# A change to a kernel

A Trainium2 kernel in raw Bass. Each change is traced through the code before it is run; then its result is given, and at the end why.

## The inputs

From the reference program:

~~~python
D_MODEL = 1024
BATCH = 1
SEQ = 512
DEPTH = 1
DEC_BATCH = 1
DEC_SEQ = 1024
PAST_LEN = 128
GRID_W = 64
HEAD_DIM = 64
N_Q_HEADS = 8
N_KV_HEADS = 2
Q_PER_KV = N_Q_HEADS // N_KV_HEADS
ATTN_WIDTH = N_Q_HEADS * HEAD_DIM
KV_WIDTH = N_KV_HEADS * HEAD_DIM
POOL_WINDOWS = (2, 4, 8, 16)
N_POOL_GROUPS = len(POOL_WINDOWS)
POOL_WIDTH = D_MODEL - ATTN_WIDTH
POOL_GROUP_DIM = POOL_WIDTH // N_POOL_GROUPS
MIX_WIDTH = ATTN_WIDTH + POOL_WIDTH
IN_WIDTH = ATTN_WIDTH + 2 * KV_WIDTH + POOL_WIDTH
D_FF = 4 * D_MODEL
Q_BLOCK = 128
ROPE_THETA = 10000.0
EPS = 1e-6
kernel_name = "hymba_attn_pool_encoder"
_drawn_inputs = setup_inputs
def setup_inputs(seed: int = 0) -> dict:
    key = jax.random.key(seed)
    ks = jax.random.split(key, 13)
    f32 = jnp.float32
    def nrm(k, shape, scale):
        return jax.random.normal(k, shape, f32) * scale
    return {
        "x_prompt": nrm(ks[0], (BATCH, SEQ, D_MODEL), 1.0),
        "x_sample": nrm(ks[1], (DEC_BATCH, DEC_SEQ, D_MODEL), 1.0),
        "norm1_g": 1.0 + nrm(ks[2], (DEPTH, D_MODEL), 0.05),
        "w_in": nrm(ks[3], (DEPTH, D_MODEL, IN_WIDTH), D_MODEL ** -0.5),
        "q_norm_g": 1.0 + nrm(ks[4], (DEPTH, HEAD_DIM), 0.05),
        "k_norm_g": 1.0 + nrm(ks[5], (DEPTH, HEAD_DIM), 0.05),
        "w_pool": nrm(ks[6], (DEPTH, N_POOL_GROUPS, POOL_GROUP_DIM, POOL_GROUP_DIM), POOL_GROUP_DIM ** -0.5),
        "pool_scale": 1.0 + nrm(ks[7], (DEPTH, POOL_WIDTH), 0.1),
        "w_out": nrm(ks[8], (DEPTH, MIX_WIDTH, D_MODEL), MIX_WIDTH ** -0.5),
        "norm2_g": 1.0 + nrm(ks[9], (DEPTH, D_MODEL), 0.05),
        "w_up": nrm(ks[10], (DEPTH, D_MODEL, D_FF), D_MODEL ** -0.5),
        "w_down": nrm(ks[11], (DEPTH, D_FF, D_MODEL), D_FF ** -0.5),
    }
def setup_inputs(seed=0):
    import zlib
    import numpy as np
    out = dict(_drawn_inputs(seed))
    spreads = {}
    factors = {'q_norm_g': 8.0, 'k_norm_g': 8.0}
    for name, (base, spread) in spreads.items():
        noise = np.random.default_rng([zlib.crc32(name.encode()), seed]).standard_normal(out[name].shape)
        drawn = base * np.exp(spread * noise) if base else spread * noise
        out[name] = __import__('jax').numpy.asarray(drawn.astype(out[name].dtype))
    for name, factor in factors.items():
        out[name] = (out[name] * factor).astype(out[name].dtype)
    return out
~~~

## The kernel

This version passes the check below. Parts that the changes do not touch are left out, as marked.

~~~python
from contextlib import ExitStack
import numpy as np
import concourse.bass as bass
from concourse import mybir
ALU = mybir.AluOpType
ACT = mybir.ActivationFunctionType
AX = mybir.AxisListType
F32 = mybir.dt.float32
F32R = mybir.dt.float32r
P = 128
D = 1024
KT = D // P
HEAD = 64
NQ, NKV = 8, 2
# ... lines 15 to 18 left out
GROUPS = 4
# ... lines 20 to 36 left out
WINDOW_STEPS = 2 * sum(g + 2 for g in range(GROUPS))
# ... lines 38 to 44 left out
def hybrid_layer(nc, x, g1, w_in, gqk, w_pool, pool_scale, w_out, g2, w_up, w_down,
                 ident_d, rope_d, edge_d, y):
    with ExitStack() as ctx:
        def sem(name):
            return ctx.enter_context(nc.semaphore(name))
        def at(name, off, shape, dt=F32):
# ... lines 51 to 78 left out
        R = X + 24576 + 4 * GROUPS * UPW
# ... lines 80 to 82 left out
        S = R + 43008
# ... lines 84 to 103 left out
        woraw = at("woraw", S + 98304, [KT, D])
        wp_raw = at("wp_raw", S + 131072, [GROUPS, P])
        wqhi = at("wqhi", R, [GROUPS, D], F32R)
        wqlo = at("wqlo", R + 16384, [GROUPS, D], F32R)
# ... lines 108 to 121 left out
        SLOTS = 7
# ... lines 123 to 180 left out
        mexp_set = sem("mexp_set")
        ssx_done = sem("ssx_done")
        msx_done = sem("msx_done")
        rsx_done = sem("rsx_done")
        xs_done = sem("xs_done")
        xT_done = sem("xT_done")
        hT_hi = sem("hT_hi")
        hT_lo = sem("hT_lo")
        qkv_done = sem("qkv_done")
        u_done = sem("u_done")
        u_saved = sem("u_saved")
        qk_copied = sem("qk_copied")
        qk_squared = sem("qk_squared")
        v_hi = sem("v_hi")
        v_lo = sem("v_lo")
        qk_summed = sem("qk_summed")
        msqk_done = sem("msqk_done")
        rsqk_done = sem("rsqk_done")
        qn_done = sem("qn_done")
        qg_done = sem("qg_done")
        cos_done = sem("cos_done")
        sin_done = sem("sin_done")
        rope_done = sem("rope_done")
        qkT_done = sem("qkT_done")
        qkT_saved = sem("qkT_saved")
        win_step = sem("win_step")
        win_done = sem("win_done")
        win_edge = sem("win_edge")
        k_hi = sem("k_hi")
        k_lo = sem("k_lo")
        k_dup = [sem("k_dup0"), sem("k_dup1")]
        vg_done = sem("vg_done")
        q_hi = sem("q_hi")
        q_lo = [sem("q_lo_prompt"), sem("q_lo_sample")]
        s_done = sem("s_done")
        max_done = sem("max_done")
        exp_done = sem("exp_done")
        inv_done = sem("inv_done")
        norm_done = sem("norm_done")
        pT_done = sem("pT_done")
        pT_hi = sem("pT_hi")
        pT_lo = sem("pT_lo")
        pv_done = sem("pv_done")
        o_copied = sem("o_copied")
        o_moved = [sem("o_moved0"), sem("o_moved1")]
        o_saved = sem("o_saved")
        wp_in = sem("wp_in")
        wp_hi = sem("wp_hi")
        wp_lo = sem("wp_lo")
# ... lines 230 to 236 stand in the diff
        wf_moved = sem("wf_moved")
        wo_in = [sem("wo_in0"), sem("wo_in1")]
        wo_hi = sem("wo_hi")
        wo_lo = sem("wo_lo")
        g2_in = sem("g2_in")
        x2_in = [sem(f"x2_in{i}") for i in range(2)]
        c_hi = sem("c_hi")
        c_lo = sem("c_lo")
        out_done = sem("out_done")
        x2_done = sem("x2_done")
        x2_stored = [sem(f"x2_stored{i}") for i in range(2)]
        ss2_done = sem("ss2_done")
        ms2_done = sem("ms2_done")
        rs2_done = sem("rs2_done")
        xs2_done = sem("xs2_done")
        xT2_done = sem("xT2_done")
        h2_hi = sem("h2_hi")
        h2_b11 = sem("h2_b11")
        h2_sum = sem("h2_sum")
        h2_lo = sem("h2_lo")
        h2_stored = [sem(f"h2_stored{q}") for q in range(QT_TILES)]
        h2_in = [sem(f"h2_in{o}") for o in range(7)]
        wu_in = sem("wu_in")
        wu_sum = sem("wu_sum")
        wu_hi = sem("wu_hi")
        wu_lo = sem("wu_lo")
        up_done = sem("up_done")
        u_sum = sem("u_sum")
        u_copied = sem("u_copied")
        relu_done = sem("relu_done")
        raw_done = sem("raw_done")
        hid_sum = sem("hid_sum")
        h_out = [sem(f"h_out{i}") for i in range(3)]
        wd_in = sem("wd_in")
        wd_sum = sem("wd_sum")
        wd_hi = sem("wd_hi")
        wd_lo = sem("wd_lo")
        h_in = [sem(f"h_in{i}") for i in range(3)]
        hid_hi = sem("hid_hi")
        hid_lo = sem("hid_lo")
        y_in = [sem(f"y_in{u}") for u in range(UNITS)]
        down_done = sem("down_done")
        acc_done = sem("acc_done")
        y_out = sem("y_out")
        FIRST = 1
        block = ctx.enter_context(nc.Block())
        STEPS, GRP = 8, 4
        class Seq:
            def __init__(self, n):
# ... lines 286 to 295 left out
            def group(self, pair, idx, u):
                return self.job(pair, idx) * GRP + u
# ... lines 298 to 304 left out
        OUTS = NQ + 2 * NQ
# ... lines 306 to 317 left out
        def scored_in(s, pair, idx, k):
# ... lines 319 to 321 left out
            return later and (*later, (k // 2 + 3) % GRP)
# ... lines 323 to 327 left out
        def exped_in(s, pair, idx, k):
# ... lines 329 to 331 left out
            return later and (*later, (k // 2 + 2) % GRP)
# ... lines 333 to 365 left out
        QUARTERS = ((0, 0), (0, 0), (1, 0), (1, 1), (1, 1), (1, 0), (0, 1))
# ... lines 367 to 387 left out
        def wd_turn(n, o):
            return SLOTS * n + WD_ORDER.index(o) + 1
        def part_of(o):
            return next((i, p.index(o)) for i, p in enumerate(PARTS) if o in p)
# ... lines 392 to 401 left out
        def _(sp):
# ... lines 403 to 446 left out
            sp.wait_ge(win_step, WINDOW_STEPS // 2)
            sp.dma_start(wp_raw[:], w_pool.rearrange("g c e -> c g e")).then_inc(wp_in, 16)
            sp.dma_start(woraw[:, 0:4], wo[:, 4:]).then_inc(wo_in[0], 16)
# ... lines 450 to 462 left out
            for idx in range(4):
                if idx == 2:
                    sp.wait_ge(s_done, seqs[1].group(NQ // 2, 0, 0))
                    sp.dma_start(woraw[:, 4:], wo[:, 0:4]).then_inc(wo_in[1], 16)
                if idx == 3:
# ... lines 468 to 471 left out
                    sp.dma_start(wolo[:, 0:3].bitcast(F32), wqlo[:, 0:3].bitcast(F32)).then_inc(wf_moved, 16)
                move_out(seqs[1], NQ // 2 - 1, idx, idx % 2)
            sp.wait_ge(wf_lo, 4)
            sp.dma_start(wolo[:, 3:4].bitcast(F32), wqlo[:, 3:4].bitcast(F32)).then_inc(wf_moved, 16)
# ... lines 476 to 586 left out
            for u in range(UNITS):
                for half, h in ((0, 0), (1, 1), (1, 0), (0, 1)):
                    done = max(o for o in range(SLOTS) if QUARTERS[o] == (half, h))
                    sp.wait_ge(acc_done, SLOTS * (UNITS * (DOWNS - 1) + u + 1) + done + 1)
# ... lines 591 to 600 left out
        def _(pe):
# ... lines 602 to 725 left out
            def scores(s, pair, idx, u):
                g = s.group(pair, idx, u)
                half = u // 2 if s.n == 0 else 0
                if u % (GRP // s.halves) == 0:
                    pe.wait_ge(q_lo[s.n], s.out(pair, idx, half) - NQ * s.n + 1)
                pe.wait_ge(k_dup[s.n], 64)
                if not isinstance(g, int) or g >= 2:
                    pe.wait_ge(exp_done, g - 1)
                kv = pair_kv(pair)
                for h in range(2):
                    qt = u if s.n else 2 * (u % 2) + h
                    key0 = h * 512 * s.n
                    out = ps[:, 2 * (u % 2) + h]
                    q = Qs[:, 2 * s.parity(pair, idx) + half, qt * P:(qt + 1) * P]
                    pe.matmul(out, q, KA[s.n][:, bass.ds(kv, 1), key0:key0 + 512].rearrange("p a c -> p (a c)"),
                              start=True, stop=False)
                    mm = pe.matmul(out, q, KB[s.n][:, bass.ds(kv, 1), key0:key0 + 512].rearrange("p a c -> p (a c)"),
                                   start=False, stop=True)
                mm.then_inc(s_done, 1)
            def transpose_p(s, pair, idx, k):
                half = s.half_of(idx, k) if s.n == 0 else 0
                if k % s.kts == 0:
                    pe.wait_ge(norm_done, s.group(pair, idx, (half + 1) * GRP // s.halves))
                if k < 2 and not (s.n == 0 and pair == 0):
                    pe.wait_ge(pT_lo, s.turn(pair, idx, k) - 1)
                for qt in range(4):
                    u, c0 = (qt, 0) if s.n else (2 * half + qt // 2, (qt % 2) * 512)
                    c0 += (k % s.kts) * P
                    mm = pe.transpose(ps[:, 4 + k % 3, qt * P:(qt + 1) * P],
                                      prob[s.parity(pair, idx)][:, u, c0:c0 + P], ident[:])
                mm.then_inc(pT_done, 1)
            def values(s, pair, idx, k):
                kt = k % s.kts
                if kt == 0:
                    n = s.out(pair, idx, s.half_of(idx, k) if s.n == 0 else 0)
                    if not isinstance(n, int) or n > 0:
                        pe.wait_ge(o_copied, n)
                if s.n and idx == 0 and k % 4 == 0:
                    pe.wait_ge(vg_done, 2 * pair + 1 + k // 4)
                pe.wait_ge(pT_lo, s.turn(pair, idx, k) + 1)
                v = Vg[:, kt] if s.n else V[:, kt, pair_kv(pair)]
                pe.matmul(ps[:, 7], v, pThi[:, k % 4], start=(kt == 0), stop=False)
                pe.matmul(ps[:, 7], v, pTlo[:, k % 4], start=False, stop=(kt == s.kts - 1)
                          ).then_inc(pv_done, 1)
            def turn_wp():
                pe.wait_ge(wp_in, 16)
                pe.wait_ge(exp_done, GROUPS_ALL - 1)
                for g in range(GROUPS):
                    mm = pe.transpose(ps[:, 0, g * P:(g + 1) * P], wp_raw[:, g], ident[:])
                mm.then_inc(wp_turned, 1)
# ... lines 776 to 782 stand in the diff
                    pe.wait_ge(wf_lo, g - 1)
                for h in range(2):
                    c = slice(h * 512, h * 512 + 512)
                    mm = three(ps[:, 2 * (g % 2) + h], wphi[:, g], wplo[:, g], wqhi[:, g, c], wqlo[:, g, c], True, True)
                mm.then_inc(folded, 1)
            FOLDS = ((2, 7), (3, 0), (3, 3), (3, 5))
            def attend(s, pair, last=False):
                for idx in range(s.per):
                    for k in range(STEPS):
                        if transposed_in(s, pair, idx, k):
                            transpose_p(*transposed_in(s, pair, idx, k))
                        ends = (k + 1) % s.kts == 0
                        if ends:
                            values(s, pair, idx, k)
                        if scored_in(s, pair, idx, k):
                            scores(*scored_in(s, pair, idx, k))
                        if not ends:
                            values(s, pair, idx, k)
                        if last and (idx, k) == (2, 3):
                            turn_wp()
                        if last and (idx, k) in FOLDS:
                            fold(FOLDS.index((idx, k)))
            def first_scores(u):
                if u == 0:
                    pe.wait_ge(qk_copied, FIRST + TT - 1)
                    pe.wait_ge(v_lo, FIRST + TT - 1)
                if u == 1:
                    pe.wait_ge(qk_copied, FIRST + TT)
                    pe.wait_ge(v_lo, FIRST + TT)
                scores(seqs[0], 0, 0, u)
            def warm(n):
                for _ in range(n):
                    pe.matmul(ps[:, 4], zeros[:, 0:P], zeros[:], start=True, stop=True)
            pe.wait_ge(warm_set, 1)
            warm(7)
            pe.wait_ge(ident_in, 16)
            pe.wait_ge(g1_in, 16)
            pe.transpose(psw[:, 3072:3072 + KT], g1r[0:KT], ident[0:KT, 0:KT]).then_inc(g1_turned, 1)
            warm(7)
            first_block()
            for n in range(1, NB - 1):
                project_block(n, False)
            project_block(NB - 1, True)
            scores(seqs[0], 1, 0, 0)
            pe.wait_ge(u_saved, FIRST + TT // 2)
            pe.wait_ge(qkT_saved, FIRST + TT)
            transpose_p(seqs[0], 0, 0, 0)
            scores(seqs[0], 1, 0, 1)
            transpose_p(seqs[0], 0, 0, 1)
# ... lines 832 to 940 left out
        def _(act):
# ... lines 942 to 984 left out
            def split_k(seg, kv):
                c0, n = SEQS[seg]
                act.wait_ge(qkT_saved, FIRST + (c0 + n) // P)
                act.wait_ge(win_step, WINDOW_STEPS // 2)
                a = kv * 64
                copy(KA[seg][a:a + 64, kv], QT[a:a + 64, 4, c0:c0 + n]).then_inc(k_hi, 1)
            def split_q(s, pair, idx, unit):
# ... lines 992 to 994 left out
                if not isinstance(j, int) or j >= 2:
                    act.wait_ge(s_done, GRP * (j - 1))
# ... lines 997 to 1052 left out
                        split_k(0, 0)
                        split_k(0, 1)
                        for unit in range(2):
                            split_q(seqs[0], 0, 0, unit)
                    if last and i == 3:
                        act.wait_ge(u_done, FIRST + TT // 2 - 1)
                        exps(seqs[0], 0, 0, 0)
                        split_q(seqs[0], 1, 0, 0)
                        exps(seqs[0], 0, 0, 1)
                    if i % 2:
                        save_qkT(t - 1)
                    if last and i == 3:
                        split_q(seqs[0], 1, 0, 1)
                        exps(seqs[0], 0, 0, 2)
                        exps(seqs[0], 0, 0, 3)
                    if i % 2:
                        save_u_columns(n, i)
                        save_qkT(t)
            first_pair()
            for n in range(NB - 1):
                project_block(n, False)
            project_block(NB - 1, True)
            def split_p(s, pair, idx, k):
                act.wait_ge(pT_done, s.turn(pair, idx, k) + 1)
                copy(pThi[:, k % 4], ps[:, 4 + k % 3]).then_inc(pT_hi, 1)
            def copy_out(s, pair, idx, half):
                n = s.out(pair, idx, half * (s.n == 0))
                last = s.kts * (half + 1) if s.n == 0 else STEPS
                act.wait_ge(pv_done, s.turn(pair, idx, last))
                if not isinstance(n, int) or n >= 2:
                    act.wait_ge(o_saved, n - 1)
                copy(o_full[:, half], ps[:, 7]).then_inc(o_copied, 1)
            def split_wp():
                act.wait_ge(wp_scaled, 1)
                copy(wphi[:], wpT[:]).then_inc(wp_hi, 1)
            def split_folded(g):
                act.wait_ge(folded, g + 1)
                copy(wohi[:, g], psw[:, g % 2 * 1024:g % 2 * 1024 + 1024]).then_inc(wf_hi, 1)
            def split_c(p):
                t, i = ORDER[p], p % 2
                if p == 0:
                    act.wait_ge(pT_done, LAST * STEPS)
                    act.wait_ge(win_step, WINDOW_STEPS)
                if p >= 2:
                    act.wait_ge(out_done, p - 1)
                copy(chi[i][:, 0:4], att_tile(t))
                copy(chi[i][:, 4:], pool_tile(t)).then_inc(c_hi, 1)
            def attend(s, pair, last=False):
                for idx in range(s.per):
# ... lines 1102 to 1113 stand in the diff
                            copy_out(s, pair, idx, s.half_of(idx, k))
                        if exped_in(s, pair, idx, k):
# ... lines 1116 to 1121 stand in the diff
            split_p(seqs[0], 0, 0, 0)
            split_q(seqs[0], 2, 0, 1)
            split_p(seqs[0], 0, 0, 1)
            exps(seqs[0], 1, 0, 1)
            for pair in range(NQ // 2):
                attend(seqs[0], pair)
            with act.Fori(0, NQ // 2 - 1) as pair:
                attend(seqs[1], pair)
            attend(seqs[1], NQ // 2 - 1, True)
            def square_x2(p):
                act.wait_ge(x2_done, p + 1)
                if p:
                    act.wait_ge(ms2_done, p)
                    act.wait_ge(ss2_done, p)
                act.activation(junk2[:], x2in[:, p % 2], ACT.Square, scale=D ** -0.5, accum_out=ssx[:]
                               ).then_inc(ss2_done, 1)
            def hi_h2(p):
                q = p // 2
                if p % 2 == 0:
                    act.wait_ge(xT2_done, p + 1)
                    if q == 0:
                        act.wait_ge(wo_lo, 4)
                        act.wait_ge(wf_moved, 2 * 16)
                    if q == 2:
                        act.wait_ge(h2_stored[0], 32)
                    if q == QT_TILES:
                        act.wait_ge(c_lo, 6)
                        act.wait_ge(h2_stored[1], 16)
                    copy(h2_half(q, 0, 0), h2_bank(q, 0)).then_inc(h2_hi, 1)
                    copy(h2_half(q, 1, 0), h2_bank(q, 1)).then_inc(h2_hi, 1)
                    act.wait_ge(h2_lo, SLOTS * q + 1)
                    copy(h2_full(q, 5), h2_bank(q, 0)).then_inc(h2_b11, 1)
                    return
                act.wait_ge(xT2_done, p + 1)
                if q == QT_TILES:
                    act.wait_ge(h2_stored[2], 32)
                for o in LATE_HALVES[:-1]:
                    act.wait_ge(h2_sum, 4 * q + max(2, LATE_SUMS.index(o) + 1))
                    copy(h2_half(q, o, 0), h2_full(q, o)).then_inc(h2_hi, 1)
                copy(h2_half(q, 6, 0), h2_bank(q, 3)).then_inc(h2_hi, 1)
            def hi_wu(w, o):
                if not (isinstance(w, int) and w == 0):
                    act.wait_ge(up_done, 2 * SLOTS * (w - 1) + o + 1)
                if o in (0, 1, 5):
                    act.wait_ge(wu_in, 16 * w + 16)
                else:
                    act.wait_ge(wu_sum, 4 * w + {4: 1, 2: 2, 3: 3, 6: 4}[o])
                src = {0: wuraw[:, 0, 0:4], 1: wuraw[:, 0, 4:8], 2: wu_s2[:], 3: wuraw[:, 1, 0:4],
                       4: wu_s1[:], 5: wuraw[:, 1, 4:8], 6: wuraw[:, 0, 4:8]}[o]
# ... lines 1171 to 1271 left out
            split_c(1)
            act.wait_ge(o_saved, OUTS)
            square_x2(0)
            for p in range(1, TT):
                if p + 1 < TT:
                    split_c(p + 1)
# ... lines 1278 to 1315 left out
        def _(dve):
# ... lines 1317 to 1319 left out
            def minus(out, a, b):
                return dve.tensor_tensor(out, a, b.bitcast(F32), ALU.subtract)
# ... lines 1322 to 1325 left out
            def split_hT(t, i):
# ... lines 1327 to 1330 left out
                minus(hTlo[i // 2][:, :, c0:c0 + P], psw[:, 0:D].rearrange("p (k c) -> p k c", k=KT),
                      hThi[i // 2][:, :, c0:c0 + P]).then_inc(hT_lo, 1)
            def split_wi(k):
                dve.wait_ge(wi_hi, k + 1)
                dve.scalar_tensor_tensor(wilo[:, k, 0:QKVW], wraw[:, k, 0:QKVW], g1c[:, k:k + 1],
                                         wihi[:, k, 0:QKVW].bitcast(F32), ALU.mult, ALU.subtract).then_inc(wi_lo, 1)
            def split_wi_u(k):
                dve.wait_ge(wi_u_hi, k + 1)
                dve.scalar_tensor_tensor(wilo[:, k, QKVW:], wraw[:, k, QKVW:], g1c[:, k:k + 1],
                                         wihi[:, k, QKVW:].bitcast(F32), ALU.mult, ALU.subtract).then_inc(wi_u_lo, 1)
# ... lines 1341 to 1355 left out
            def split_k(seg, kv):
# ... lines 1357 to 1359 left out
                minus(KB[seg][a:a + 64, kv], QT[a:a + 64, 4, c0:c0 + n], KA[seg][a:a + 64, kv]
                      ).then_inc(k_lo, 1)
            def split_q(pair, unit):
# ... lines 1363 to 1365 left out
                minus(Qs[b:b + 64, slot], QT[a:a + 64, pair, 0:SEQ_P], Qs[a:a + 64, slot]).then_inc(q_lo[0], 1)
# ... lines 1367 to 1375 left out
            def split_v(t, bank):
                dve.wait_ge(v_hi, t + 1)
                minus(V[:, bass.ds(t, 1), :, HEAD:].rearrange("p a v d -> p (a v) d"),
# ... lines 1379 to 1413 left out
                gain_qk(0)
                sum_squares(1)
                split_hT(2, 2)
                scale_x(3, 1)
                rotate(0, 0)
                scale_qk(1)
                gain_qk(1)
                split_hT(3, 3)
                rotate(1, 1)
                scale_x(4, 0)
            def project_block(n, last):
                for i in range(2 if isinstance(n, int) and n == 0 else 0, 4):
                    t = n * 4 + i
                    split_v(t, 1 if last and i == 2 else 3)
                    sum_squares(t)
                    if not (last and i >= 2):
                        split_hT(t + 2, (i + 2) % 4)
                    if not (last and i >= 1):
                        scale_x(t + 3, (i + 3) % 2)
                    if last and i == 1:
                        split_k(0, 0)
                        split_k(0, 1)
                        split_q(0, 0)
                        split_q(0, 1)
                    if last and i == 3:
                        maxes(seqs[0], 0, 0, 0)
                    scale_qk(t)
                    gain_qk(t)
                    if last and i == 3:
                        maxes(seqs[0], 0, 0, 1)
                    rotate(t, i)
            first_pair()
            for n in range(NB - 1):
                project_block(n, False)
            project_block(NB - 1, True)
            def group_values(pair, part):
                k0, k1 = part * 4, part * 4 + 4
                t0 = SEQS[1][0] // P
                dve.tensor_copy(Vg[:, k0:k1], V[:, t0 + k0:t0 + k1, bass.ds(pair_kv(pair), 1), :]
                                .rearrange("p t a d -> p t (a d)").bitcast(F32)).then_inc(vg_done, 1)
            def split_p(s, pair, idx, k):
                dve.wait_ge(pT_hi, s.turn(pair, idx, k) + 1)
                minus(pTlo[:, k % 4], ps[:, 4 + k % 3], pThi[:, k % 4]).then_inc(pT_lo, 1)
            def scale_wp():
                dve.wait_ge(wp_turned, 1)
                dve.wait_ge(pool_in, 2 * 16)
                dve.wait_ge(vg_done, NQ)
                dve.tensor_tensor(wpT[:], ps[:, 0].rearrange("p (g c) -> p g c", g=GROUPS),
                                  pscale[:].unsqueeze(2).to_broadcast([P, GROUPS, P]), ALU.mult).then_inc(wp_scaled, 1)
# ... lines 1463 to 1471 stand in the diff
            def split_wo(k):
                dve.wait_ge(wo_hi, k + 1)
                minus(wolo[:, k + 4], woraw[:, k + 4], wohi[:, k + 4]).then_inc(wo_lo, 1)
            def split_c(p):
                t, i = ORDER[p], p % 2
                dve.wait_ge(c_hi, p + 1)
                minus(clo[i][:, 0:4], att_tile(t), chi[i][:, 0:4])
                minus(clo[i][:, 4:], pool_tile(t), chi[i][:, 4:]).then_inc(c_lo, 1)
            def attend(s, pair, last=False):
                for idx in range(s.per):
                    for k in range(STEPS):
                        if s.n == 0 and pair < 2 and k == 4:
# ... lines 1484 to 1499 stand in the diff
                            dve.wait_ge(pv_done, s.turn(pair, 0, 0))
                            group_values(pair, 1)
                        if s.n and idx == 3 and k == 6 and not last:
                            dve.wait_ge(pv_done, s.turn(pair, 3, 4))
                            group_values(pair + 1, 0)
                        if transposed_in(s, pair, idx, k):
# ... lines 1506 to 1511 stand in the diff
                                if q_split and q_split[0].n == 0:
                                    split_q(q_split[1], q_split[3])
            split_q(1, 0)
            inverses(seqs[0], 0, 0, 0)
            maxes(seqs[0], 0, 0, 2)
            split_q(1, 1)
            inverses(seqs[0], 0, 0, 1)
            maxes(seqs[0], 0, 0, 3)
            inverses(seqs[0], 0, 0, 2)
            maxes(seqs[0], 1, 0, 0)
            inverses(seqs[0], 0, 0, 3)
            split_q(2, 0)
            split_p(seqs[0], 0, 0, 0)
            inverses(seqs[0], 1, 0, 0)
            split_q(2, 1)
            maxes(seqs[0], 1, 0, 1)
            split_p(seqs[0], 0, 0, 1)
            maxes(seqs[0], 1, 0, 2)
            for pair in range(NQ // 2):
                attend(seqs[0], pair)
            with dve.Fori(0, NQ // 2 - 1) as pair:
                attend(seqs[1], pair)
            attend(seqs[1], NQ // 2 - 1, True)
            def residual(p):
                i = p % 2
                dve.wait_ge(out_done, p + 1)
                dve.wait_ge(x2_in[i], 16 * (p // 2) + 16)
                dve.tensor_tensor(x2in[:, i], x2in[:, i], psw[:, i * 1024:(i + 1) * 1024], ALU.add
                                  ).then_inc(x2_done, 1)
            def scale_x2(p):
                dve.wait_ge(rs2_done, p + 1)
                if p:
                    dve.wait_ge(xT2_done, p)
                dve.scalar_tensor_tensor(xs2[:], x2in[:, p % 2], rsx[:, 0:1], g2b[:], ALU.mult, ALU.mult
                                         ).then_inc(xs2_done, 1)
            def lo_h2(p):
                q = p // 2
                if p % 2 == 0:
                    for n, (o, b) in enumerate(((0, 0), (1, 1))):
                        dve.wait_ge(h2_hi, SLOTS * q + n + 1)
                        minus(h2_half(q, o, 1), h2_bank(q, b), h2_half(q, o, 0)).then_inc(h2_lo, 1)
                    return
                if q == QT_TILES:
                    dve.wait_ge(h2_stored[2], 32)
                raw = {o: h2_full(q, o) for o in (2, 3, 4, 5)}
                dve.wait_ge(xT2_done, p + 1)
                dve.wait_ge(h2_b11, q + 1)
                dve.tensor_tensor(raw[4], h2_bank(q, 2), raw[5], ALU.subtract).then_inc(h2_sum, 1)
                dve.wait_ge(h2_sum, 4 * q + 1)
                dve.tensor_tensor(raw[2], h2_bank(q, 3), raw[4], ALU.subtract).then_inc(h2_sum, 1)
                dve.wait_ge(h2_sum, 4 * q + 2)
                dve.tensor_tensor(raw[3], raw[2], raw[5], ALU.subtract).then_inc(h2_sum, 1)
                dve.wait_ge(h2_sum, 4 * q + 3)
                dve.tensor_tensor(raw[5], h2_bank(q, 1), raw[2], ALU.subtract).then_inc(h2_sum, 1)
                dve.wait_ge(h2_sum, 4 * q + 4)
                for n, o in enumerate(LATE_HALVES):
                    dve.wait_ge(h2_hi, SLOTS * q + 3 + n)
                    minus(h2_half(q, o, 1), h2_bank(q, 3) if o == 6 else raw[o], h2_half(q, o, 0)).then_inc(h2_lo, 1)
            dve.wait_ge(pv_done, seqs[1].turn(NQ // 2, 0, 0))
            a11, a12, a21, a22 = (wuraw[:, f, 4 * k:4 * k + 4] for f, k in ((0, 0), (0, 1), (1, 0), (1, 1)))
            def sum_wu(w, k):
# ... lines 1573 to 1582 left out
                out, a, b, op = ((wu_s1[:], a21, a22, ALU.add), (wu_s2[:], wu_s1[:], a11, ALU.subtract),
                                 (a21, a11, a21, ALU.subtract), (a12, a12, wu_s2[:], ALU.subtract))[k]
                dve.tensor_tensor(out, a, b, op).then_inc(wu_sum, 1)
            def lo_wu(w, o):
# ... lines 1587 to 1590 left out
                minus(wulo[o][:], src, wuhi[o][:]).then_inc(wu_lo, 1)
            for k in range(4):
                split_wo(k)
            split_c(1)
# ... lines 1595 to 1597 left out
            for p in range(1, TT):
                if p + 1 < TT:
                    split_c(p + 1)
# ... lines 1601 to 1621 left out
            def sum_hid(s, k):
# ... lines 1623 to 1627 left out
                o, x1, x2, op = ((4, h12[:], out_slot(5), ALU.add), (3, out_slot(0), h12[:], ALU.subtract),
                                 (2, out_slot(4), out_slot(0), ALU.subtract),
                                 (6, out_slot(1), out_slot(2), ALU.subtract))[k]
# ... lines 1631 to 1667 left out
            def sum_wd(k):
# ... lines 1669 to 1676 left out
                out, a, b, op = ((b12, b22, b12, ALU.subtract), (wd_t2[0][:], b12, b11, ALU.add),
                                 (b21, b21, wd_t2[0][:], ALU.subtract), (b11, b22, wd_t2[0][:], ALU.subtract))[k]
                dve.tensor_tensor(out, a, b, op).then_inc(wd_sum, 1)
            def lo_wd(n, z, o):
# ... lines 1681 to 1685 left out
                minus(wdlo[z][o][:], src, wdhi[z][o][:]).then_inc(wd_lo, 1)
            def lo_part(m, i):
                dve.wait_ge(hid_hi, 3 * m + i + 1)
                minus(hidlo[i][:], hin[i][:], hidhi[i][:]).then_inc(hid_lo, 1)
# ... lines 1690 to 1747 left out
        def _(pool):
# ... lines 1749 to 1755 left out
            def rsqrt_mean(out, tmp, total, eps, started, done, n):
                pool.tensor_tensor(tmp, total, eps, ALU.add).then_inc(started, 1)
                pool.wait_ge(started, n + 1)
                pool.tensor_tensor(out, tmp, mexp[:, 0:tmp.shape[1]], ALU.pow).then_inc(done, 1)
# ... lines 1760 to 1773 left out
            def window_step(k):
# ... lines 1775 to 1794 left out
                pool.tensor_tensor(up[:, g, c0:c0 + n], sums, up[:, g, c0:c0 + n], ALU.subtract
# ... lines 1796 to 1801 left out
                        norm_x(t + 3)
                    pool.wait_ge(qk_summed, FIRST + t + 1)
                    pool.wait_ge(qn_done, FIRST + t)
                    rsqrt_mean(rsqk[:], msqk[:], ssqk[:], epsqk[:], msqk_done, rsqk_done, FIRST + t)
                    if opens:
                        norm_x(t + 3)
                    pool.wait_ge(qg_done, t + 1)
                    pool.wait_ge(rope_in[i % 2], 16 * (t // 2) + 16)
                    pool.wait_ge(rope_done, FIRST + t)
                    q4 = qn[:].rearrange("p h (a s f) -> p h a s f", a=2, s=2)
                    o4 = qsin[:].rearrange("p h (a s f) -> p h a s f", a=2, s=2)
                    sn = rope[:, i % 2, 1].rearrange("p (a s f) -> p a s f", a=2, s=2)
                    for to in range(2):
                        ins = pool.tensor_tensor(o4[:, :, :, to], q4[:, :, :, 1 - to],
                                                 sn[:, :, to].unsqueeze(1).to_broadcast([P, NQK, 2, HEAD // 4]),
                                                 ALU.mult)
                    ins.then_inc(sin_done, 1)
                    if n == 1 and i % 2:
                        pool.wait_ge(u_saved, FIRST + SEQ_P // 256)
                        pool.wait_ge(pool_in, 2 * 16)
                        for k in range(i // 2 * 7, i // 2 * 7 + 7):
                            window_step(k)
            for n in range(NB - 1):
                project_block(n, False)
            project_block(NB - 1, True)
            assert len(steps) == WINDOW_STEPS
            done = WINDOW_STEPS // 2
            def normalize(s, pair, idx, u):
                b = s.parity(pair, idx)
                pool.wait_ge(inv_done, s.group(pair, idx, u) + 1)
                for h in range(s.tiles):
                    p = prob[b][:, u, h * s.len:(h + 1) * s.len]
                    q = u * s.tiles + h
                    ins = pool.tensor_scalar(p, p, rinv[:, b, q:q + 1], 1.0, ALU.mult, ALU.mult)
                ins.then_inc(norm_done, 1)
            def split_q(s, pair, idx, normalized):
                a, b = idx % 2 * 64, (1 - idx % 2) * 64
                c0, m = s.start + idx // 2 * 512, s.out(pair, idx, 0) - NQ + 1
                pool.wait_ge(norm_done, normalized)
                if done:
                    pool.wait_ge(win_step, done)
                pool.wait_ge(q_hi, NQ + m)
                pool.tensor_tensor(Qs[b:b + 64, 2 * (idx % 2)], QT[a:a + 64, pair, c0:c0 + 512],
                                   Qs[a:a + 64, 2 * (idx % 2)].bitcast(F32), ALU.subtract).then_inc(q_lo[1], 1)
                pool.wait_ge(q_lo[1], m)
            def add_out(n, normalized):
                half = n % 2
                pair, c0 = (n // 2, 0) if n < NQ else ((n - NQ) // 4, SEQS[1][0] + (n - NQ) % 4 // 2 * 512)
                a = half * 64
# ... lines 1851 to 1858 stand in the diff
                pool.wait_ge(o_moved[half], 16 * (n // 2 + 1))
                pool.tensor_tensor(att_out(a, pair, c0),
                                   o_full[a:a + 64, half].rearrange("p (s c) -> p s c", s=2),
                                   o_part[a:a + 64].rearrange("p (s c) -> p s c", s=2), ALU.add).then_inc(o_saved, 1)
                pool.wait_ge(o_saved, n + 1)
            def round_wq(g):
                pool.wait_ge(wo_in[0], 16)
# ... lines 1866 to 1872 stand in the diff
                    pool.wait_ge(s_done, GROUPS_ALL)
                    pool.wait_ge(win_step, WINDOW_STEPS)
                pool.tensor_scalar(wohi[:, k + 4], woraw[:, k + 4], 1.0, 1.0, ALU.mult, ALU.mult).then_inc(wo_hi, 1)
            for u in range(GRP):
                normalize(seqs[0], 0, 0, u)
            normalize(seqs[0], 1, 0, 0)
            pool.wait_ge(u_saved, FIRST + TT // 2)
            pool.wait_ge(u_done, FIRST + TT // 2)
            for s in seqs:
                for pair in range(NQ // 2):
                    for idx in range(s.per):
                        nxt, nxt2, nxt3 = (later_job(s, pair, idx, a) for a in (1, 2, 3))
                        n, g = s.out(pair, idx, 0), s.group(pair, idx, 0)
                        if nxt:
                            normalize(*nxt, 1)
# ... lines 1888 to 1900 stand in the diff
                            for k in range(2):
                                round_wq(2 * (n - OUTS + 4) + k)
                        if nxt2:
                            normalize(*nxt2, 0)
# ... lines 1905 to 1910 stand in the diff
            for k in range(4):
                split_wo(k)
            add_out(OUTS - 1, GROUPS_ALL)
            def norm_x2(p):
                pool.wait_ge(ss2_done, p + 1)
                if p:
                    pool.wait_ge(xs2_done, p)
                rsqrt_mean(rsx[:], msx[:], ssx[:], epsx[:], ms2_done, rs2_done, p)
            for p in range(TT):
                norm_x2(p)
            def sum_wd(n, z):
                b11, b12, b21, b22 = (wdraw[:, :, f, h] for f, h in ((0, 0), (0, 1), (1, 0), (1, 1)))
                pool.wait_ge(wd_in, 16 * n + 16)
                pool.tensor_tensor(b12, b22, b12, ALU.subtract).then_inc(wd_sum, 1)
                pool.wait_ge(wd_sum, 4 * n + 1)
                if isinstance(n, int) and n == 1:
                    for i in range(3):
                        pool.wait_ge(h_out[i], 32 * CHUNKS)
                else:
                    pool.wait_ge(down_done, SLOTS * (UNITS * n - UNITS + 1))
                pool.tensor_tensor(wd_t2[z][:], b12, b11, ALU.add).then_inc(wd_sum, 1)
                pool.wait_ge(wd_sum, 4 * n + 2)
                pool.wait_ge(wd_lo, SLOTS * n + 2)
                pool.tensor_tensor(b21, b21, wd_t2[z][:], ALU.subtract).then_inc(wd_sum, 1)
                pool.tensor_tensor(b11, b22, wd_t2[z][:], ALU.subtract).then_inc(wd_sum, 1)
            def sum_last(k):
                s = 2 * CHUNKS - 1
                if k == 0:
                    pool.wait_ge(down_done, SLOTS + 4)
                    pool.wait_ge(raw_done, 4 * s + 4)
                    for i in (1, 2):
                        pool.wait_ge(h_out[i], 16 * s)
                pool.wait_ge(hid_sum, 4 * s + (0, 0, 1, 3)[k])
                o, x1, x2, op = ((4, h12[:], out_slot(5), ALU.add), (3, out_slot(0), h12[:], ALU.subtract),
                                 (2, out_slot(4), out_slot(0), ALU.subtract),
                                 (6, out_slot(1), out_slot(2), ALU.subtract))[k]
                pool.tensor_tensor(out_slot(o), x1, x2, op).then_inc(hid_sum, 1)
            for k in range(4):
                sum_last(k)
            sum_wd(1, 1)
            with pool.Fori(1, DOWNS // 2) as h:
                for z in range(2):
                    sum_wd(h * 2 + z, z)
def rope_tables():
    f32 = np.float32
    n_freq = HEAD // 4
    inv = (f32(THETA) ** (-np.arange(n_freq, dtype=f32) / f32(n_freq))).astype(f32)
    out = []
    for _, n in SEQS:
# ... lines 1960 to 2004 left out
~~~

## The check

Each version is built for the chip and then run in the instruction-level simulator with its race detector on. The run must end, and the outputs must be finite and agree with the reference within bounds. A version can fail by a data race, a semaphore race, a deadlock, NaN or inf, wrong values, a read of memory that it has not written, or a refusal by the build. The simulator fills memory that was never written with NaN and refuses most reads of bytes that still belong to an earlier tile.

## Change 1, to the kernel above

~~~diff
--- before.py
+++ after.py
@@ -230,7 +230,7 @@
         wp_turned = sem("wp_turned")
         wp_scaled = sem("wp_scaled")
         wq_hi = sem("wq_hi")
-        wq_lo = [sem("wq_lo_dve"), sem("wq_lo_pool")]
+        wq_lo = sem("wq_lo")
         folded = sem("folded")
         wf_hi = sem("wf_hi")
         wf_lo = sem("wf_lo")
@@ -776,7 +776,7 @@
             def fold(g):
                 pe.wait_ge(wp_lo, 1)
                 pe.wait_ge(wq_hi, g + 1)
-                pe.wait_ge(wq_lo[g // 2], g % 2 + 1)
+                pe.wait_ge(wq_lo, g + 1)
                 if g == 1:
                     pe.wait_ge(exp_done, GROUPS_ALL)
                 if g >= 2:
@@ -1102,12 +1102,6 @@
                     for k in range(STEPS):
                         if s.n == 0 and pair < 2 and k == 2:
                             split_k(1, pair)
-                        if last and (idx, k) in ((3, 1), (3, 2), (3, 4), (3, 6)):
-                            split_folded((1, 2, 4, 6).index(k))
-                        if last and (idx, k) == (3, 0):
-                            split_c(0)
-                        if last and (idx, k) == (2, 5):
-                            split_wp()
                         if transposed_in(s, pair, idx, k):
                             split_p(*transposed_in(s, pair, idx, k))
                         if k % s.kts == s.kts - 1:
@@ -1116,6 +1110,12 @@
                             exps(*exped_in(s, pair, idx, k))
                         if q_split_in(s, pair, idx, k):
                             split_q(*q_split_in(s, pair, idx, k))
+                        if last and (idx, k) == (2, 5):
+                            split_wp()
+                        if last and (idx, k) == (2, 6):
+                            split_c(0)
+                        if last and (idx, k) in ((3, 1), (3, 2), (3, 4), (3, 6)):
+                            split_folded((1, 2, 4, 6).index(k))
             split_q(seqs[0], 2, 0, 0)
             act.wait_ge(u_done, FIRST + TT // 2)
             exps(seqs[0], 1, 0, 0)
@@ -1463,9 +1463,6 @@
             def split_wp():
                 dve.wait_ge(wp_hi, 1)
                 minus(wplo[:], wpT[:], wphi[:]).then_inc(wp_lo, 1)
-            def split_wq(g):
-                dve.wait_ge(wq_hi, g + 1)
-                minus(wqlo[:, g], woraw[:, g], wqhi[:, g]).then_inc(wq_lo[0], 1)
             def split_folded(g):
                 dve.wait_ge(wf_hi, g + 1)
                 minus(wqlo[:, g], psw[:, g % 2 * 1024:g % 2 * 1024 + 1024], wohi[:, g]).then_inc(wf_lo, 1)
@@ -1484,16 +1481,6 @@
                             split_k(1, pair)
                         if s.n == 0 and pair == 2 and k == 2:
                             group_values(0, 0)
-                        if last and (idx, k) == (2, 4):
-                            scale_wp()
-                        if last and (idx, k) == (2, 6):
-                            split_wp()
-                        if last and (idx, k) in ((2, 3), (2, 5)):
-                            split_wq(k // 2 - 1)
-                        if last and (idx, k) == (3, 1):
-                            split_c(0)
-                        if last and (idx, k) in ((3, 2), (3, 3), (3, 5), (3, 7)):
-                            split_folded((2, 3, 5, 7).index(k))
                         if inverted_in(s, pair, idx, k):
                             inverses(*inverted_in(s, pair, idx, k))
                         if s.n and idx == 0 and k == 1:
@@ -1506,6 +1493,14 @@
                             split_p(*transposed_in(s, pair, idx, k))
                         if scored_in(s, pair, idx, k):
                             maxes(*scored_in(s, pair, idx, k))
+                        if last and (idx, k) == (2, 4):
+                            scale_wp()
+                        if last and (idx, k) == (2, 6):
+                            split_wp()
+                        if last and (idx, k) == (2, 7):
+                            split_c(0)
+                        if last and (idx, k) in ((3, 1), (3, 2), (3, 4), (3, 6)):
+                            split_folded((1, 2, 4, 6).index(k))
                         if k == 6:
                             for kq in (4, 6):
                                 q_split = q_split_in(s, pair, idx, kq)
@@ -1851,8 +1846,8 @@
                 pool.wait_ge(norm_done, normalized)
                 if done:
                     pool.wait_ge(win_step, done)
-                if n == OUTS - 2:
-                    pool.wait_ge(wq_lo[1], 2)
+                if n in (OUTS - 3, OUTS - 2):
+                    pool.wait_ge(wq_lo, 2 * (n - OUTS + 4))
                 if n == OUTS - 1:
                     pool.wait_ge(wo_hi, 4)
                 pool.wait_ge(o_copied, n + 1)
@@ -1866,7 +1861,7 @@
                 pool.tensor_scalar(wqhi[:, g], woraw[:, g], 1.0, 1.0, ALU.mult, ALU.mult).then_inc(wq_hi, 1)
             def split_wq(g):
                 pool.wait_ge(wq_hi, g + 1)
-                pool.tensor_tensor(wqlo[:, g], woraw[:, g], wqhi[:, g].bitcast(F32), ALU.subtract).then_inc(wq_lo[1], 1)
+                pool.tensor_tensor(wqlo[:, g], woraw[:, g], wqhi[:, g].bitcast(F32), ALU.subtract).then_inc(wq_lo, 1)
             def split_wo(k):
                 if k == 0:
                     pool.wait_ge(wo_in[1], 16)
@@ -1888,13 +1883,14 @@
                             normalize(*nxt, 2)
                         if n == OUTS - 2:
                             normalize(*nxt, 3)
+                            split_wq(1)
                         if n and n < OUTS - 1:
                             add_out(n - 1, min(g + GRP + 3 + (n == OUTS - 2), GROUPS_ALL))
                         if nxt and n != OUTS - 2:
                             normalize(*nxt, 3)
                         if nxt3 and nxt3[0].n:
                             split_q(*nxt3, g + 2 * GRP)
-                        if g >= GRP and done < WINDOW_STEPS:
+                        if (s.n or pair < 2) and done < WINDOW_STEPS:
                             window_step(done)
                             done += 1
                         if n in (OUTS - 4, OUTS - 3):
@@ -1905,6 +1901,8 @@
                         elif nxt:
                             split_wq(2)
                             split_wq(3)
+                        if n == OUTS - 3:
+                            split_wq(0)
                         if s.n == 0:
                             add_out(n, g + 2 * GRP + 1)
             add_out(OUTS - 2, GROUPS_ALL)
~~~

### Trace

1. The hunks, in order.
 - `wq_lo` becomes one semaphore in place of a DVE/Pool pair.
 - PE `fold(g)` waits `wq_lo >= g + 1`.
 - ACT `attend`: `split_wp`, `split_c(0)` and `split_folded` move to the end of the step body, and `split_c(0)` goes from (3,0) to (2,6).
 - DVE `split_wq` is removed.
 - DVE `attend`: `scale_wp`, `split_wp` and `split_c(0)` come after `split_p`/`maxes`. `split_c(0)` is at (2,7), `split_folded` at (3,1),(3,2),(3,4),(3,6).
 - Pool `add_out` waits `wq_lo` for n = 21 and 22.
 - Pool `split_wq` increments the single semaphore.
 - Pool loop: `split_wq(1)` enters at n = 22, `split_wq(0)` at n = 21, and the window-step condition changes.

2. Numbers. `OUTS` = 8 + 16 = 24. The last pair has n = 20..23, jobs 16..19. There are 20 jobs, so 80 score groups if `GROUPS_ALL` counts them all. `WINDOW_STEPS` = 2(2+3+4+5) = 28, and `done` starts at 14.

3. Does `wq_lo` reach each wait? Pool at n = 20 rounds slices 0,1. At n = 21 it rounds 2,3, then runs `split_wq(0)`: value 1. At n = 22 `split_wq(1)` runs before `add_out(21)`: value 2, and that call waits 2·(21−20) = 2. Next `nxt2` is empty and `nxt` is not, so slices 2 and 3 follow: value 4. `add_out(22)` after the loop waits 2·2 = 4. Each wait has its increments earlier on the same queue.

4. Which slice does each count stand for? Increments come only from Pool, in order 0,1,2,3, and `fold(g)` waits g+1. Each `split_wq(g)` waits `wq_hi >= g+1`; the rounds for 0..3 precede it. Pool's cores may run apart, but completion gates the semaphore, as the Trainium skill's GPSIMD page states. No second engine can fill the count.

5. Could a later writer of `wqlo[:, g]` overtake PE? DVE `split_folded(g)` waits `wf_hi >= g+1`, which ACT gives after `folded >= g+1`, which PE gives after the matmuls of that fold. Pool write, PE read and DVE overwrite are ordered.

6. Do the removed DVE waits on `wq_hi` protect anything else? `scale_wp` writes `wpT` at (2,4). It waits `wp_turned`; PE reaches `turn_wp` at (2,3) after the first transposes of job 18, which need `norm_done` for all of job 18. Pool finishes that normalization in iteration n = 21, after the rounds of n = 20. The old knowledge still reaches DVE through PE.

7. Window steps: the old condition took jobs 1..14. The new one takes jobs 0, 1, then 4..15: 2 + 12 = 14 steps, so `done` = 28 at n = 19. ACT's wait for 28 in `split_c(0)` comes three jobs later. Step 14 now runs in job 0, after `u_saved >= FIRST + TT // 2` and `u_done`, both waited before the loop. It also follows `normalize(*nxt, 3)`, hence the exponent at job 0, k = 3, which ACT issues after `split_k(1, 0)`. DVE's `split_k(1,0)` at k = 4 comes before it as well, since DVE issues the inverse for that group later in the same step. If the step's scratch shared those K bytes, the later steps would overwrite live K in the passing kernel too. The step body is left out.

8. `split_c(0)` on ACT at (2,6). It waits `pT_done >= LAST * STEPS`; `LAST` is not printed. The passing place (3,0) allows no value beyond job 18's end, 19·8 = 152 for full steps, unless PE had got ahead: PE's transposes run two steps ahead and ACT must feed them. At (2,6) ACT has just run `split_p` for (3,0), which waits `pT_done >= 153`. So 152 is already met and the moved call cannot stall.

9. Is the attention data it reads saved? The old place came after `copy_out` of n = 22, which waits `o_saved >= 21`. The new place is before it; the preceding copy, n = 21, waits only 20. Is that a lost edge? Transpose (3,0) needs `norm_done` for all of job 19. Pool normalizes job 19, u = 1..3 in iteration n = 22, after `add_out(20)` and its `o_saved >= 21`. So transpose turn 152 carries `o_saved >= 21` into ACT at (2,6). The knowledge equals the old one, and the question closes.

10. DVE `split_c(0)` at (2,7) waits `c_hi >= 1`, given by ACT at (2,6). Its `clo` write inherits the `pT_done` and `win_step` edges. PE's last scores, job 19 u = 3 at (2,1), are finished too.

11. Cycle search across (2,3)..(3,7).
 - PE (2,3) `turn_wp`, DVE (2,4) `scale_wp`, ACT (2,5) `split_wp`, DVE (2,6) `split_wp`, PE (2,7) `fold(0)`: each consumer is at or after its producer's step. DVE (2,6) first needs ACT's split of (3,0), from PE's transpose at (2,6), before the fold.
 - PE (3,0) waits `o_copied >= 23`. ACT gives it at (2,7), needing `values(2,7)`, which PE issues before `fold(0)`.
 - `fold(1)` needs `wq_lo` 2, which Pool gives before waiting for out 21's move.
 - `fold(2)` at (3,3) needs `wf_lo >= 1`, from DVE (3,1), and `wq_lo` 3. Pool reaches that after `add_out(21)`, needing `o_copied >= 22` from (1,7) and a move the sync queue issues in idx 1.
 - `fold(3)` at (3,5) needs `wf_lo >= 2`, from DVE (3,2). ACT (3,4) and (3,6) read folds issued at (3,3) and (3,5).
 No cycle appears.

12. PSUM: `fold(0)` writes banks 0,1, `fold(1)` banks 2,3; folds 2 and 3 reuse them after `wf_lo` 1 and 2. ACT reads a pair, then DVE after `wf_hi`. `transpose_p` uses banks 4..6 and values bank 7. The skill's PSUM rule that two engines may not touch one bank and quadrant together is kept by these waits.

13. Does the earlier Pool write of `wqlo[:, 0]` meet an older tenant of R+16384? At n = 21 Pool has passed `normalize` of job 19, u = 0, so scores through group 76 are over, groups 77..79 perhaps not. `wqhi`, in the same R range, was already written from n = 20. The tenant list is left out, so a clash at this offset is not shown. Operands stay SBUF only, legal for GpSimd.

14. Weighing: the riskiest new access with a visible ordering question is ACT's `split_c(0)` before `copy_out(22)`, and it closes through `norm_done` and `pT_done >= 153`. The early write of `wqlo[:, 0]` remains the uncertainty, from unprinted addresses. No printed line leads to a failure, so the forecast is that the version passes.

Verdict before the run: it passes the check (chance of passing: 80 in 100).

### Result

The version passed the check. It also gave the right result on a Trainium2 chip.

## Why change 1 passed

A near version failed with a data race:

~~~text
RaceCondition: Serialization hazard (Pool instruction with Q7 core 4 reading SBUF partitions 64-79 then Pool instruction with Q7 core 0 reading SBUF partitions 64-79): the earlier instruction is Pool instruction #276 and engine Pool is only synchronized with Pool instructions through #275 when the current instruction issues; two Q7 cores both reading, or both writing, the same 16 SBUF partitions at the same time can corrupt data and hang the Pool engine (seen on trn2 hardware). Make the Pool engine wait for the earlier instruction's completion before it issues the current one.
Earlier instruction:
[cut]
~~~

From that version to this one:

~~~diff
--- before.py
+++ after.py
@@ -1847,6 +1847,6 @@
                 if done:
                     pool.wait_ge(win_step, done)
-                if n == OUTS - 2:
-                    pool.wait_ge(wq_lo, 4)
+                if n in (OUTS - 3, OUTS - 2):
+                    pool.wait_ge(wq_lo, 2 * (n - OUTS + 4))
                 if n == OUTS - 1:
                     pool.wait_ge(wo_hi, 4)
~~~

The easiest place to break is the Pool queue in the iteration n = 22. The change issues `split_wq(1)` directly before `add_out(21)`. `split_wq(1)` reads all partitions from start 0, so Q7 core 4 reads partitions 64-79. In `add_out(21)`, `half = n % 2` is 1 and `a = half * 64` is 64, so the cores count from partition 64 and core 0 reads 64-79.

The rule comes from the message: two Q7 cores may not both read, or both write, the same 16 partitions at once, whatever the addresses. The GPSIMD page supports its base, since consecutive Pool instructions are not a barrier between cores.

`pool.wait_ge(wq_lo, 2 * (n - OUTS + 4))` gives 2 for n = 21, which is the completion count of `split_wq(0)` and `split_wq(1)`. The near version waited for `wq_lo` only at `OUTS - 2`, that is at 22, with value 4. Its `add_out(21)` had `norm_done` for the normalizations but nothing for `split_wq(1)`. The message's core 4 then core 0, with Pool synchronized only through #275, fits this pair; #276 is likely `split_wq(1)`.

At `add_out(22)` both versions wait for 4. The final `add_out(23)`, again at start 64, is covered by `wo_hi` 4.

The trace in hindsight. The forecast was right, but the deciding hazard was never tested. Step 3 computed the wait at `add_out(21)` as 2 and showed that it can be met, without asking what it prevents. Step 4 noted that the cores may run apart, yet used this only for the semaphore count. No step looked at the operand start of 64 in `add_out(21)`, and step 14 names the ACT `split_c(0)` as riskiest instead. 

Steps 7 and 13 rested on left-out lines, the window step body and the tenants of R. Steps 8 to 11 also lean on the unprinted `transposed_in` and `LAST`. The pass settles the step 7 and step 13 doubts for this check, and the deadlock question of step 11. The chip gave the right result as well.

To carry over. When a full-partition Pool instruction is moved next to a Pool instruction whose operands start at partition 64, check that Pool waits for the completion of the first before issuing the second, even where they share no bytes.
